# Weight sums for the seven-product down-projection blocks moved from the vector engine to GpSimd, with the vector engine's low-part split reordered

A Trainium2 kernel in raw Bass, reviewed for correctness before it was run.

## The reference

~~~python
import math
import jax, jax.numpy as jnp
from jax import lax
import numpy as np
D_MODEL = 2048
BATCH = 1
SEQ = 256
DEPTH = 2
CHUNK = 64
HEAD_DIM = 64
ROPE_THETA = 10000.0
EPS = 1e-6
NEG_INF = -1e30
A_HEADS = 8
A_BACK = 8
REL_CLIP = 128
A_WIDTH = A_HEADS * HEAD_DIM
B_HEADS = 16
B_KV_HEADS = 2
B_GROUP = B_HEADS // B_KV_HEADS
WINDOW = 128
B_BACK = WINDOW // CHUNK - 1
B_WIDTH = B_HEADS * HEAD_DIM
B_KV_WIDTH = B_KV_HEADS * HEAD_DIM
C_HEADS = 4
C_DIM = HEAD_DIM
C_VDIM = 2 * HEAD_DIM
C_WIDTH = C_HEADS * C_VDIM
Q_BLOCK = 128
MIX_WIDTH = A_WIDTH + B_WIDTH + C_WIDTH
IN_COLS = [A_WIDTH, A_WIDTH, A_WIDTH, B_WIDTH, B_KV_WIDTH, B_KV_WIDTH, C_WIDTH, C_WIDTH, C_WIDTH]
IN_WIDTH = sum(IN_COLS)
D_FF = 4 * D_MODEL
kernel_name = "hybrid_chunk_streaming_encoder"
def rmsnorm(x, g):
    xf = x.astype(jnp.float32)
    y = xf * lax.rsqrt(jnp.mean(xf * xf, axis=-1, keepdims=True) + EPS)
    return (y * g.astype(jnp.float32)).astype(x.dtype)
def rope_tables(seq, dtype):
    inv_freq = 1.0 / (ROPE_THETA ** (jnp.arange(0, HEAD_DIM, 2, dtype=jnp.float32) / HEAD_DIM))
    ang = jnp.arange(seq, dtype=jnp.float32)[:, None] * inv_freq[None, :]
    ang = jnp.concatenate([ang, ang], axis=-1)
    return jnp.cos(ang).astype(dtype), jnp.sin(ang).astype(dtype)
def apply_rope(x, cos, sin):
    shape = (1, x.shape[1]) + (1,) * (x.ndim - 3) + (x.shape[-1],)
    c, s = cos.reshape(shape), sin.reshape(shape)
    half = x.shape[-1] // 2
    rot = jnp.concatenate([-x[..., half:], x[..., :half]], axis=-1)
    return x * c + rot * s
def chunk_band(t, n_back):
    b, s, h, d = t.shape
    nc = s // CHUNK
    tc = t.reshape(b, nc, CHUNK, h, d)
    pad = jnp.pad(tc, ((0, 0), (n_back, 0), (0, 0), (0, 0), (0, 0)))
    return jnp.concatenate([pad[:, j:j + nc] for j in range(n_back + 1)], axis=2)
def band_valid(nc, n_back):
    c = jnp.arange(nc)[:, None]
    j = jnp.arange(n_back + 1)[None, :]
    return jnp.repeat((c - n_back + j) >= 0, CHUNK, axis=1)
def mixer_chunked_relbias(q, k, v, q_g, k_g, rel_bias):
    b, s, h, d = q.shape
    nc = s // CHUNK
    q = rmsnorm(q, q_g)
    k = rmsnorm(k, k_g)
    qc = q.reshape(b, nc, CHUNK, h, d)
    kb = chunk_band(k, A_BACK)
    vb = chunk_band(v, A_BACK)
    scores = jnp.einsum('bnqhd,bnkhd->bnhqk', qc, kb).astype(jnp.float32) * (d ** -0.5)
    band_len = (A_BACK + 1) * CHUNK
    rel = (A_BACK * CHUNK + jnp.arange(CHUNK))[:, None] - jnp.arange(band_len)[None, :]
    idx = jnp.clip(rel, -REL_CLIP, REL_CLIP) + REL_CLIP
    scores = scores + rel_bias.astype(jnp.float32)[:, idx][None, None]
    valid = band_valid(nc, A_BACK)
    scores = jnp.where(valid[None, :, None, None, :], scores, NEG_INF)
    p = jax.nn.softmax(scores, axis=-1)
    out = jnp.einsum('bnhqk,bnkhd->bnqhd', p.astype(v.dtype), vb)
    return out.reshape(b, s, h * d)
def mixer_swa_sinks(q, k, v, q_g, k_g, sinks, cos, sin):
    b, s, h, d = q.shape
    nc = s // CHUNK
    q = apply_rope(rmsnorm(q, q_g), cos, sin)
    k = apply_rope(rmsnorm(k, k_g), cos, sin)
    qc = q.reshape(b, nc, CHUNK, B_KV_HEADS, B_GROUP, d)
    kb = chunk_band(k, B_BACK)
    vb = chunk_band(v, B_BACK)
    scores = jnp.einsum('bnqhgd,bnjhd->bnhgqj', qc, kb).astype(jnp.float32) * (d ** -0.5)
    valid = band_valid(nc, B_BACK)
    scores = jnp.where(valid[None, :, None, None, None, :], scores, NEG_INF)
    sink = jnp.broadcast_to(
        sinks.astype(jnp.float32).reshape(1, 1, B_KV_HEADS, B_GROUP, 1, 1),
        scores.shape[:-1] + (1,))
    p = jax.nn.softmax(jnp.concatenate([scores, sink], axis=-1), axis=-1)[..., :-1]
    out = jnp.einsum('bnhgqj,bnjhd->bnqhgd', p.astype(v.dtype), vb)
    return out.reshape(b, s, h * d)
def mixer_diff(q, k, v, q_g, k_g, lq1, lk1, lq2, lk2, subln_g, lam_init, cos, sin):
    b, s = q.shape[0], q.shape[1]
    q = apply_rope(rmsnorm(q, q_g), cos, sin)
    k = apply_rope(rmsnorm(k, k_g), cos, sin)
    lam = (jnp.exp(jnp.sum(lq1.astype(jnp.float32) * lk1.astype(jnp.float32)))
           - jnp.exp(jnp.sum(lq2.astype(jnp.float32) * lk2.astype(jnp.float32))) + lam_init)
    outs = []
    for i in range(s // Q_BLOCK):
        kend = (i + 1) * Q_BLOCK
        qi = q[:, i * Q_BLOCK:kend]
        ki = k[:, :kend]
        vi = v[:, :kend]
        scores = jnp.einsum('bqhpd,bkhpd->bhpqk', qi, ki).astype(jnp.float32) * (C_DIM ** -0.5)
        q_chunk = (i * Q_BLOCK + jnp.arange(Q_BLOCK)) // CHUNK
        k_chunk = jnp.arange(kend) // CHUNK
        allowed = k_chunk[None, :] <= q_chunk[:, None]
        scores = jnp.where(allowed[None, None, None], scores, NEG_INF)
        p = jax.nn.softmax(scores, axis=-1)
        diff = p[:, :, 0] - lam * p[:, :, 1]
        outs.append(jnp.einsum('bhqk,bkhd->bqhd', diff.astype(v.dtype), vi))
    out = jnp.concatenate(outs, axis=1)
    out = rmsnorm(out, subln_g) * (1.0 - lam_init)
    return out.reshape(b, s, C_WIDTH)
def setup_inputs(seed: int = 0) -> dict:
    key = jax.random.key(seed)
    ks = jax.random.split(key, 20)
    f32 = jnp.float32
    def nrm(k, shape, scale):
        return jax.random.normal(k, shape, f32) * scale
    def gain(k, shape):
        return 1.0 + 0.02 * jax.random.normal(k, shape, f32)
    L = DEPTH
    return {
        "x": jax.random.normal(ks[0], (BATCH, SEQ, D_MODEL), f32),
        "norm1_g": gain(ks[1], (L, D_MODEL)),
        "w_in": nrm(ks[2], (L, D_MODEL, IN_WIDTH), D_MODEL ** -0.5),
        "a_qnorm_g": gain(ks[3], (L, HEAD_DIM)),
        "a_knorm_g": gain(ks[4], (L, HEAD_DIM)),
        "a_rel_bias": nrm(ks[5], (L, A_HEADS, 2 * REL_CLIP + 1), 0.1),
        "b_qnorm_g": gain(ks[6], (L, HEAD_DIM)),
        "b_knorm_g": gain(ks[7], (L, HEAD_DIM)),
        "b_sinks": nrm(ks[8], (L, B_HEADS), 0.5),
        "c_qnorm_g": gain(ks[9], (L, C_DIM)),
        "c_knorm_g": gain(ks[10], (L, C_DIM)),
        "c_lambda_q1": nrm(ks[11], (L, C_DIM), 0.1),
        "c_lambda_k1": nrm(ks[12], (L, C_DIM), 0.1),
        "c_lambda_q2": nrm(ks[13], (L, C_DIM), 0.1),
        "c_lambda_k2": nrm(ks[14], (L, C_DIM), 0.1),
        "c_subln_g": gain(ks[15], (L, C_VDIM)),
        "w_out": nrm(ks[16], (L, MIX_WIDTH, D_MODEL), MIX_WIDTH ** -0.5),
        "norm2_g": gain(ks[17], (L, D_MODEL)),
        "w_up": nrm(ks[18], (L, D_MODEL, D_FF), D_MODEL ** -0.5),
        "w_down": nrm(ks[19], (L, D_FF, D_MODEL), D_FF ** -0.5),
    }
def reference(x, norm1_g, w_in, a_qnorm_g, a_knorm_g, a_rel_bias, b_qnorm_g, b_knorm_g, b_sinks,
              c_qnorm_g, c_knorm_g, c_lambda_q1, c_lambda_k1, c_lambda_q2, c_lambda_k2, c_subln_g,
              w_out, norm2_g, w_up, w_down):
    b, s, _ = x.shape
    cos, sin = rope_tables(s, x.dtype)
    splits = np.cumsum(IN_COLS)[:-1].tolist()
    for l in range(DEPTH):
        h = rmsnorm(x, norm1_g[l])
        proj = h @ w_in[l]
        aq, ak, av, bq, bk, bv, cq, ck, cv = jnp.split(proj, splits, axis=-1)
        out_a = mixer_chunked_relbias(
            aq.reshape(b, s, A_HEADS, HEAD_DIM), ak.reshape(b, s, A_HEADS, HEAD_DIM),
            av.reshape(b, s, A_HEADS, HEAD_DIM), a_qnorm_g[l], a_knorm_g[l], a_rel_bias[l])
        out_b = mixer_swa_sinks(
            bq.reshape(b, s, B_HEADS, HEAD_DIM), bk.reshape(b, s, B_KV_HEADS, HEAD_DIM),
            bv.reshape(b, s, B_KV_HEADS, HEAD_DIM), b_qnorm_g[l], b_knorm_g[l], b_sinks[l], cos, sin)
        lam_init = 0.8 - 0.6 * math.exp(-0.3 * l)
        out_c = mixer_diff(
            cq.reshape(b, s, C_HEADS, 2, C_DIM), ck.reshape(b, s, C_HEADS, 2, C_DIM),
            cv.reshape(b, s, C_HEADS, C_VDIM), c_qnorm_g[l], c_knorm_g[l],
            c_lambda_q1[l], c_lambda_k1[l], c_lambda_q2[l], c_lambda_k2[l], c_subln_g[l],
            lam_init, cos, sin)
        mixed = jnp.concatenate([out_a, out_b, out_c], axis=-1)
        x = x + mixed @ w_out[l]
        h2 = rmsnorm(x, norm2_g[l])
        x = x + jnp.square(jax.nn.relu(h2 @ w_up[l])) @ w_down[l]
    return x
_drawn_inputs = setup_inputs
def setup_inputs(seed=0):
    import zlib
    import numpy as np
    out = dict(_drawn_inputs(seed))
    spreads = {}
    factors = {'norm1_g': 3.223,
     'a_qnorm_g': 8.0,
     'a_knorm_g': 8.0,
     'a_rel_bias': 6.883,
     'b_qnorm_g': 8.0,
     'b_knorm_g': 8.0,
     'b_sinks': 8.0,
     'c_qnorm_g': 5.85,
     'c_knorm_g': 5.398,
     'c_lambda_q1': 4.092,
     'c_lambda_q2': 3.028,
     'c_lambda_k2': 2.67,
     'c_subln_g': 6.217}
    for name, (base, spread) in spreads.items():
        noise = np.random.default_rng([zlib.crc32(name.encode()), seed]).standard_normal(out[name].shape)
        drawn = base * np.exp(spread * noise) if base else spread * noise
        out[name] = __import__('jax').numpy.asarray(drawn.astype(out[name].dtype))
    for name, factor in factors.items():
        out[name] = (out[name] * factor).astype(out[name].dtype)
    return out
~~~

## The kernel before

This version passed the check below.

Parts that the change does not touch are left out, as marked.

~~~python
from contextlib import ExitStack
import concourse.bass as bass
import numpy as np
from concourse import mybir
F32 = mybir.dt.float32
F32R = mybir.dt.float32r
I32 = mybir.dt.int32
ALU = mybir.AluOpType
ACT = mybir.ActivationFunctionType
AX_X = mybir.AxisListType.X
P = 128
D = 2048
SEQ = 256
DEPTH = 2
CHUNK = 64
HD = 64
EPS = 1e-6
MASKED = -8e30
RT = SEQ // P
KT = D // P
IN_W = 4352
D_FF = 4 * D
CW = 512
REL = 128
RB = 2 * REL + 1
EXT = 384
PROJ = [("Cq", 2816, 512), ("Ck", 3328, 512), ("Cv", 3840, 512), ("Bkv", 2560, 256), ("Bq0", 1536, 512),
        ("Bq1", 2048, 512), ("Aq", 0, 512), ("Ak", 512, 512), ("Av", 1024, 512)]
NPROJ = len(PROJ)
UPC = 8
QK = [0, 1, 3, 4, 5, 6, 7]
ROPED = [0, 1, 3, 4, 5]
PU = NPROJ * UPC
PAIRS_CB, PAIRS_A = [6, 7, 2, 3, 4, 5], [0, 1]
OUT = ([(c, k) for c in (0, 1) for k in PAIRS_CB] + [(c, k) for k in PAIRS_A for c in (0, 1)]
       + [(c, k) for c in (2, 3) for k in PAIRS_CB + PAIRS_A])
OUT_LAST = {c: PU + max(i for i, u in enumerate(OUT) if u[0] == c) for c in range(4)}
UP0 = PU + len(OUT)
LOOP0 = UP0 + 32
LOOPS, LOOP_UNITS = 3, 64
DOWN3 = LOOP0 + LOOPS * LOOP_UNITS
UNITS = DOWN3 + 32
AHEAD = 4
RAWS = 8
FIRST_LOADS = 4
CHUNKS = NPROJ + 4 + 4 + 4 * LOOPS + 2
EVICTIONS = [(CHUNKS - 1) // 2, CHUNKS // 2]
LOOP_EVICTIONS = 2
PAIR_UNITS = 32
KPS = 8
SEVEN = (1, 3, 5, 7)
BLOCKS = {b: [kp % 4 for kp in SEVEN if kp // 4 == b] for b in range(2)}
SEVENS = (LOOPS * 2 + 1) * len(SEVEN)
TURN_OUTS = 9
LAYER_OUTS = LOOPS * TURN_OUTS + 4
TAIL = DOWN3 + 2 * KPS
TURNS = LOOPS + 1
SUMMED_UNITS = list(range(55, 83, 2))
SUMMED_PAIR = [LOOP0 + LOOP_UNITS * i + 16 * d + m for i in range(LOOPS) for d in range(2) for m in (0, 8)]
SUMMED_PAIR += [DOWN3, DOWN3 + 8]
SUMMED_UNITS += SUMMED_PAIR
NEGATED_AHEAD = 6
VECTOR_SPLITS = UNITS - len(SUMMED_UNITS)
POOL_SCALES = {61: 6, 69: 7}
JOBS = 32
PAIRS = JOBS // 2
PAIR_AT = {**{25 + 4 * h: h for h in range(4)}, **{49 + 2 * n: 4 + n for n in range(8)}, **{71 + 2 * n: 12 + n for n in range(4)}}
EXPS = {s + 1: n for s, n in PAIR_AT.items()}
SCORES_AT = {s - (7 <= n <= 12 or n == 15): n for s, n in PAIR_AT.items()}
COMBINE = {s + 3: n for s, n in PAIR_AT.items() if n < 4}
WEIGHT = {s + (1 if n == 4 else 2): n for s, n in PAIR_AT.items() if n >= 4}
EXPS_FIRST = [s for s, n in EXPS.items() if n == 4]
FILLS = 28
PROBS_T = {**{s + 5: n for s, n in PAIR_AT.items() if n < 4},
           **{s + 3 + m: 2 * n - 4 + m for s, n in PAIR_AT.items() if n >= 4 for m in range(2)}}
VALUES = {s + (7 if n < 4 else 7 if n == 11 else 5): n for s, n in PAIR_AT.items()}
MIXES = len(VALUES)
POST_C = {46: 0, 50: 1}
T_USE = {**{n + 3: ("x1", 5 + n) for n in range(3)}, 14: ("qk", 0, 0), 15: ("qk", 0, 1), 23: ("qk", 1, 0), 24: ("qk", 1, 1),
         39: ("qk", 3, 0), 46: ("qk", 4, 0), 47: ("qk", 4, 1), 53: ("qk", 5, 0), 55: ("qk", 5, 1), 57: ("mixC", 6),
         59: ("qk", 6, 0), 61: ("qk", 6, 1), 65: ("mixC", 7), 67: ("qk", 7, 0), 69: ("qk", 7, 1)}
for _c in range(4):
    for _n in range(2):
        T_USE[OUT_LAST[_c] + 2 + 2 * _n + (3 if _c == 1 else 0)] = ("x2", 2 * _c + _n)
for _n in range(4):
    T_USE[DOWN3 + 21 + 2 * _n] = ("x1", _n)
T_USE[DOWN3 + 29] = ("x1", 4)
T_STEPS = sorted(T_USE)
T_NUMBER = {s: n for n, s in enumerate(T_STEPS)}
T_USES = len(T_STEPS)
T_BEFORE = 6
PANEL_STEPS = [s for s in T_STEPS if T_USE[s][0] != "qk"]
PANEL_NUMBER = {s: n for n, s in enumerate(PANEL_STEPS)}
PANELS = len(PANEL_STEPS)
PANELS_BEFORE = 5
PANEL_OF_MIX = {T_USE[s][1]: n for n, s in enumerate(PANEL_STEPS) if T_USE[s][0] == "mixC"}
FIRST_X2 = min(n for n, s in enumerate(PANEL_STEPS) if T_USE[s][0] == "x2")
NORM_AT = {11: (0, 1), 13: (0, 0), 20: (1, 1), 22: (1, 0), 38: (3, 0), 45: (4, 0), 46: (4, 1), 52: (5, 0), 54: (5, 1),
           58: (6, 0), 60: (6, 1), 66: (7, 0), 68: (7, 1)}
NORMS = list(NORM_AT.values())
ROPES = [(0, 0), (1, 0), (3, 0), (3, 1), (4, 0), (4, 1), (5, 0), (5, 1)]
STATS_AT = {8 * c + 7 + 1: c for c in QK}
STATS_EARLY = (56, 64)
EARLY_PANELS = [s for s in PANEL_STEPS if s < UPC]
FIRST_HI = {**{s: [s + 3] for s in range(6)}, 6: [9, 10], 7: [11]}
FIRST_SPLITS = {**{s: [s + 2] for s in range(6)}, 6: [8, 9], 7: [10, 11]}
# ... lines 107 to 110 left out
C_ID, C_MASK, C_MASKB, C_COS, C_SIN, CONSTS = 0, 128, 384, 640, 704, 768
# ... lines 112 to 115 left out
CONST_COS = P
CONST_SIN, CONST_MASK, CONST_MASKB = CONST_COS + 64, CONST_COS + 128, CONST_COS + 132
ON_CHIP = CONST_MASKB + 4
BIG = 3.0e38
# ... lines 120 to 126 left out
def encoder(nc, x_in, norm1_g, w_in, a_qnorm_g, a_knorm_g, a_rel_bias, b_qnorm_g, b_knorm_g, b_sinks, c_qnorm_g,
            c_knorm_g, c_lambda_q1, c_lambda_k1, c_lambda_q2, c_lambda_k2, c_subln_g, w_out, norm2_g, w_up, w_down,
            consts, out):
    with ExitStack() as ctx:
        def sb(name, shape, dt=F32):
            return ctx.enter_context(nc.sbuf_tensor(name, shape, dt))
        def sem(name):
            return ctx.enter_context(nc.semaphore(name))
# ... lines 135 to 144 left out
        with ExitStack() as mlp_only:
            def over(name, shape, dt=F32):
                return mlp_only.enter_context(nc.sbuf_tensor(name, shape, dt))
# ... lines 148 to 165 left out
        with ExitStack() as mlp_only:
            row_scale = mlp_only.enter_context(nc.sbuf_tensor("row_scale", [P, SEQ], F32))
        gains = sb("gains", [P, DEPTH, 4, HD])
        with ExitStack() as mlp_only:
            s_raw = mlp_only.enter_context(nc.sbuf_tensor("s_raw", [P, 2, 4, P], F32))
# ... lines 171 to 184 left out
        psum = ctx.enter_context(nc.psum_tensor("psum", [P, 8, CW], F32))
# ... lines 186 to 188 left out
        ext_dram = nc.dram_tensor("ext_bias", (DEPTH, 8, EXT), F32, kind="Internal").ap()
# ... lines 190 to 254 left out
        H_CHUNKS = 16
        class Place:
            def __init__(self, l, i=None):
                self.l, self.i = l, i
            def at(self, per_layer, n, per_turn=0):
                v = self.l * per_layer + n
                return v if self.i is None else v + self.i * per_turn
            def unit(self, u):
                return self.at(UNITS, u, LOOP_UNITS)
            def evictions(self, chunk):
# ... lines 265 to 326 left out
        def pair_at(pl, u):
# ... lines 328 to 330 left out
            return None
        def seven_at(pl, u):
            at = pair_at(pl, u)
            if at is None or at[2] // 2 not in SEVEN:
# ... lines 335 to 337 left out
        def sevens_after(pl, d):
            return pl.l * SEVENS + (2 * pl.i + d + 1) * len(SEVEN)
        def k_blocks(kp):
            return 8 * (kp // 4) + kp % 4, 8 * (kp // 4) + kp % 4 + 4
        def sums_made(pl, s, part, c, k, lag):
# ... lines 343 to 354 left out
        def load_x(eng, k):
            cols = slice(k * 2 * P, (k + 1) * 2 * P)
            eng.dma_start(x[:, :, cols], x_in[0, :, cols].rearrange("(r p) n -> p r n", p=P)).then_inc(x_loaded[k], 16)
        block = ctx.enter_context(nc.Block())
        @block.sync
        def _(sp):
            def raw_is_free(pl, u):
                if is_summed(pl, u - RAWS):
                    sp.wait_ge(*lo_sum_of(pl, u - RAWS))
                    if has_own_lo(pl, u - RAWS):
                        sp.wait_ge(hi_ready, pl.unit(u - RAWS + 1))
                else:
                    sp.wait_ge(split_done, vector_splits(pl.unit(u - RAWS + 1)) + RAWS)
            def load(pl, u, w, width, offset, cols):
                raw_is_free(pl, u)
                sp.dma_start(raw_ring[:, u % RAWS, :, 0:cols],
                             bass.AP(w.tensor, offset, [[width, P], [P * width, 2], [1, cols]])).then_inc(raw_loaded[u % RAWS], 16)
            def load_proj(pl, u, layer):
                chunk, k, cols = proj_or_out(u % UNITS)
# ... lines 374 to 406 left out
            def load_pair(pl, u, turn, d, m):
                raw_is_free(pl, u)
                row = turn * D + k_blocks(m // 2)[m % 2] * P
                sp.dma_start(raw_ring[:, u % RAWS, :, :].rearrange("p j n -> p (j n)"),
                             bass.AP(w_down.tensor, pl.l * (D_FF * D) + row * D + d * 2 * CW, [[D, P], [1, 2 * CW]])).then_inc(raw_loaded[u % RAWS], 16)
            def mlp(pl, s, part, buf, c, k, n):
                u = s + FIRST_LOADS
# ... lines 414 to 451 left out
        def _(pe):
            def unit_is_split(pl, u):
                if is_summed(pl, u):
                    pe.wait_ge(*lo_sum_of(pl, u))
                else:
                    pe.wait_ge(split_done, vector_splits(pl.unit(u + 1)) + RAWS)
            def rows_unit(pl, u, src, kts, chunk, first, last, cols):
                slot, p, bank = u % AHEAD, chunk % 2, banks(chunk)
                if first and chunk:
                    pe.wait_ge(evicted[p], pl.evictions(chunk))
                if first and not chunk:
                    pe.wait_ge(maxed, pl.at(JOBS, 1))
                    pe.wait_ge(pt_copied, pl.at(FILLS, 1))
                pe.wait_ge(hi_ready, pl.unit(u + 1))
                final = pl.l == DEPTH - 1 and u == UNITS - 1
                tiles = [(j, kt, r) for j, kt in enumerate(kts) for r in range(RT)]
# ... lines 468 to 479 left out
            def up_unit(pl, u, k, chunk):
# ... lines 481 to 483 left out
                if k == 0 and pl.i is not None and chunk == 18:
                    pe.wait_ge(pair_out, pl.at(LAYER_OUTS, 9, TURN_OUTS))
                pe.wait_ge(hi_ready, pl.unit(u + 1))
                tiles = [(2 * k + j, f, slot, j) for j in range(2) for f in range(4)]
                for kt, f, w, j in tiles:
# ... lines 489 to 510 left out
            QUARTERS = [(1, 1), (0, 0), (0, 1), (1, 0)]
            def pair_steps(pl, s, d, m):
# ... lines 513 to 521 left out
                else:
                    pe.wait_ge(hi_ready, pl.unit(s + 1))
                    kt = b if half else a
                    for n, (r, h) in enumerate(QUARTERS):
# ... lines 526 to 532 left out
                    mm.then_inc(unit_done, 1)
            def seven_products(pl, s, d, kp, a, b):
                i, first, last = SEVEN.index(kp), kp == SEVEN[0], kp == KPS - 1
                _, number = seven_at(pl, s)
                if d == 0:
                    pe.wait_ge(s_done, pl.l * 2 * TURNS + 2 * pl.i + kp // 4 + 1)
                if first and d == 0:
                    pe.wait_ge(evicted[0], pl.evictions(18))
# ... lines 541 to 543 left out
                def own():
                    if first and d == 1:
                        pe.wait_ge(totals_out, pl.l * TURNS + pl.i + 1)
                    pe.wait_ge(hi_ready, pl.unit(s + 1))
                    three(psum[:, 0, :], h_tile(a, 0), w_tile(s, 0), first, lambda: unit_is_split(pl, s))
                    three(psum[:, 1, :], s_tile(0), w_tile(s, 1), first).then_inc(unit_done, 2 if swap else 1)
                def quarters():
                    pe.wait_ge(hi_ready, pl.unit(s + 2))
                    mm = three(quarter(0, 0), h_tile(b, 0), w_tile(s + 1, 0), False, lambda: unit_is_split(pl, s + 1))
                    if last:
# ... lines 554 to 565 left out
                products = [(quarter(1, 0), h_tile(b, 1), 2, False), (psum[:, 2, :], s_tile(1), 1, first), (psum[:, 3, :], s_tile(2), 0, first)]
                pe.wait_ge(t_hi_ready, number + 1)
                if last:
                    bank, of, t, _ = products.pop(0)
                    mm = three(bank, of, [t_hi[:, t, :], t_lo[:, t, :]], False, lambda: pe.wait_ge(t_lo_ready, number + 1))
                    mm.then_inc(pair_done, 1)
                for bank, (a_hi, a_lo), t, start in products:
                    pe.matmul(bank, a_hi, t_hi[:, t, :], start=start, stop=False, skip_group_check=True)
                    pe.matmul(bank, a_lo, t_hi[:, t, :], start=False, stop=False, skip_group_check=True)
                pe.wait_ge(t_lo_ready, number + 1)
                for bank, (a_hi, a_lo), t, start in products:
                    mm = pe.matmul(bank, a_hi, t_lo[:, t, :], start=False, stop=True, skip_group_check=True)
# ... lines 578 to 587 left out
            def use_t(pl, s):
                use = T_USE[s]
                if use[0] == "qk":
                    c = use[1]
                    pe.wait_ge(normed, pl.at(len(NORMS), NORMS.index(use[1:]) + 1))
                    if c == 3:
                        blocks = [head_sq[:, r * SEQ + g * P:r * SEQ + (g + 1) * P] for g in range(2) for r in range(RT)]
# ... lines 595 to 708 left out
            def mlp(pl, s, part, buf, c, k, n):
# ... lines 710 to 727 left out
                else:
                    if k == 0 and c == 2:
                        pe.wait_ge(pair_out, pl.l * LAYER_OUTS + LOOPS * TURN_OUTS + 2)
                    if k == 0 and c == 3:
                        pe.wait_ge(totals_out, (pl.l + 1) * TURNS)
# ... lines 733 to 754 left out
        def _(act):
            def split_hi(pl, u, cols=CW):
                act.wait_ge(raw_loaded[u % RAWS], pl.at(16 * UNITS // RAWS, 16 * (u // RAWS + 1), 16 * LOOP_UNITS // RAWS))
                act.wait_ge(unit_done, pl.unit(u + 1))
                seven = seven_at(pl, u)
                if seven is not None and seven[0] == 0:
                    act.wait_ge(t1_ready, seven[1] + 1)
                act.copy(w_hi[:, u % AHEAD, :, 0:cols], raw_ring[:, u % RAWS, :, 0:cols]).then_inc(hi_ready, 1)
                if seven is not None and seven[0] == 1:
                    act.wait_ge(t_raw_ready, seven[1] + 1)
                    if seven[1]:
                        act.wait_ge(sevens_done, seven[1])
                    act.copy(t_hi[:, :, :], t_raw[:, :, :]).then_inc(t_hi_ready, 1)
                if is_summed(pl, u) and not has_own_lo(pl, u):
                    act.activation(w_lo[:, u % AHEAD, :, :], raw_ring[:, u % RAWS, :, :], ACT.Copy, scale=-1.0).then_inc(lo_negated, 1)
            def negate_ahead(pl, u):
                act.wait_ge(raw_loaded[u % RAWS], pl.at(16 * UNITS // RAWS, 16 * (u // RAWS + 1), 16 * LOOP_UNITS // RAWS))
                layer, v = divmod(pl.unit(u), UNITS)
                n = SUMMED_PAIR.index(v)
                if n or layer:
                    act.wait_ge(unit_done, (layer if n else layer - 1) * UNITS + SUMMED_PAIR[n - 1] + 1 + AHEAD)
                act.activation(lo_own[:, :, :], raw_ring[:, u % RAWS, :, :], ACT.Copy, scale=-1.0).then_inc(lo_negated, 1)
            def hi_of_panel(pl, s, n=None):
                if n is None:
# ... lines 779 to 787 left out
            def square_x(pl, which, c, count, waits):
                for s, v in waits:
                    act.wait_ge(s, v)
                for r in range(RT):
                    if count is not None or r:
                        act.wait_ge(x_squared, r if count is None else count + r)
                    act.activation(junk, x[:, r, c * CW:(c + 1) * CW], ACT.Square,
                                   accum_out=x_sums[:, which, r, c:c + 1]).then_inc(x_squared, 1)
            def evict_proj(pl, c):
                name, _, cols = PROJ[c]
                p, bank = c % 2, banks(c)
                act.wait_ge(unit_done, pl.unit(8 * c + 8 + AHEAD))
                if c == 0:
                    act.wait_ge(rstd_ready, pl.at(2, 1))
# ... lines 802 to 884 left out
            def activations(pl, s, part, c, k, n):
                if part == "up" and k == UPC - 1:
                    act.wait_ge(unit_done, pl.unit(s + 1 + AHEAD))
                    act.copy(mlp_t[c % 2][:, :].rearrange("p (f q) -> p f q", f=4), up_banks(n)[:, :, SEQ:2 * SEQ]).then_inc(lo_out, 1)
                late = late_chunk(s, part, c, k, 1)
# ... lines 890 to 903 left out
                    negate_ahead(pl, s + NEGATED_AHEAD)
                if pl.l < DEPTH - 1 or s + AHEAD < UNITS:
                    split_hi(pl, s + AHEAD)
                activations(pl, s, part, c, k, n)
                if s in EXPS_X2:
                    cc = EXPS_X2[s]
                    square_x(pl, 1, cc, pl.at(16, 8 + 2 * cc), [(evicted[(NPROJ + cc) % 2], pl.evictions(NPROJ + cc) + 1)])
                if s in EXPS_X1_LATE and used(pl, s):
                    cc = EXPS_X1_LATE[s]
                    m = CHUNKS - 4 + cc
                    square_x(pl, 0, cc, pl.at(16, 16 + 2 * cc), [(x_summed, pl.l + 1) if cc < 2 else (evicted[m % 2], pl.evictions(m) + 1)])
            def tables():
                act.wait_ge(ext_ready, 1)
                act.dma_start(ext_dram.rearrange("l h n -> (l h) n"), rel_rows[:, 0:EXT]).then_inc(ext_stored, 16)
                act.wait_ge(lam_dot, 1)
                act.activation(lam[:, :], lam[:, :], ACT.Exp).then_inc(lam_exp, 1)
            act.dma_start(const[:, 0:P], consts[:, C_ID:C_ID + P]).then_inc(ident_loaded, 16)
            act.sem_inc(pv_copied, 1)
            start = Place(0)
            for n in range(2):
                hi_of_panel(start, None, n)
                split_hi(start, n)
            split_hi(start, 2)
            for l in range(DEPTH):
                layer_steps(act, l, mix, mlp)
        @block.vector
        def _(dve):
            links = [0]
            def link(ins):
                links[0] += 1
                ins.then_inc(dve_chain, 1)
                dve.wait_ge(dve_chain, links[0])
            def split_lo(pl, u, cols=CW, then=None):
                after = seven_at(pl, u + 1)
                if after is not None and after[0] == 0:
                    first_sums(pl, u + 1)
                if then is not None:
                    then()
                seven = seven_at(pl, u)
                if seven is not None and seven[0] == 0:
                    dve.wait_ge(t2_ready, seven[1] + 1)
                    dve.tensor_tensor(t_raw[:, 2, :], raw_ring[:, (u + 1) % RAWS, 0, :], t_raw[:, 1, :], ALU.subtract).then_inc(t_raw_ready, 1)
                dve.wait_ge(hi_ready, pl.unit(u + 1))
                dve.tensor_tensor(w_lo[:, u % AHEAD, :, 0:cols], raw_ring[:, u % RAWS, :, 0:cols],
                                  w_hi[:, u % AHEAD, :, 0:cols].bitcast(F32), ALU.subtract).then_inc(split_done, 1)
                if after is not None and after[0] == 0:
                    dve.wait_ge(t1_ready, after[1] + 1)
                    dve.tensor_tensor(t_raw[:, 1, :], raw_ring[:, (u + 2) % RAWS, 1, :], raw_ring[:, (u + 1) % RAWS, 1, :],
                                      ALU.subtract).then_inc(t2_ready, 1)
                if seven is not None and seven[0] == 1:
                    if pair_at(pl, u)[1:] == (1, 2 * SEVEN[0] + 1):
                        take_totals(pl, pair_at(pl, u)[0])
                    dve.wait_ge(t_hi_ready, seven[1] + 1)
                    dve.tensor_tensor(t_lo[:, :, :], t_raw[:, :, :], t_hi[:, :, :].bitcast(F32), ALU.subtract).then_inc(t_lo_ready, 1)
            def first_sums(pl, u):
                for v in (u, u + 1):
                    dve.wait_ge(raw_loaded[v % RAWS], pl.at(16 * UNITS // RAWS, 16 * (v // RAWS + 1), 16 * LOOP_UNITS // RAWS))
                number = seven_at(pl, u)[1]
                if number:
                    dve.wait_ge(t_lo_ready, number)
                b11, b12, b22 = raw_ring[:, u % RAWS, 0, :], raw_ring[:, u % RAWS, 1, :], raw_ring[:, (u + 1) % RAWS, 1, :]
                dve.tensor_tensor(t_raw[:, 0, :], b22, b12, ALU.subtract)
                dve.tensor_tensor(b12, b12, b11, ALU.subtract).then_inc(t1_ready, 1)
            def token_sums(b):
                own, _, nb = s_places(b)
                fs = slice(own.start - 8 * b, own.stop - 8 * b, own.step)
                a1, a2 = (t[:, :].rearrange("p (f q) -> p f q", f=4)[:, fs, :] for t in mlp_t)
                a11, a21, a12, a22 = a1[:, :, 0:P], a1[:, :, P:2 * P], a2[:, :, 0:P], a2[:, :, P:2 * P]
                out = [s_raw[:, 0:nb, n, :] for n in range(4)]
                link(dve.tensor_tensor(out[0], a21, a22, ALU.add))
                dve.tensor_tensor(out[2], a11, a21, ALU.subtract)
                link(dve.tensor_tensor(out[1], out[0], a11, ALU.subtract))
                dve.tensor_tensor(out[3], a12, out[1], ALU.subtract).then_inc(s_raw_ready, 1)
            def token_lo(b, count):
                _, where, nb = s_places(b)
                dve.wait_ge(s_hi_ready, count + 1)
                dve.tensor_tensor(s_lo[:, where, :, :], s_raw[:, 0:nb, :, :], s_hi[:, where, :, :].bitcast(F32), ALU.subtract).then_inc(s_done, 1)
            def quarter_x(r, h, d):
                return x[:, r, (2 * d + h) * CW:(2 * d + h + 1) * CW]
            def take_quarters(pl, s, d, which):
                for n in which:
                    if n == 0:
                        dve.wait_ge(unit_done, pl.unit(s + 1 + AHEAD))
                    else:
                        dve.wait_ge(pair_done, pl.at(LOOPS * 6 + 3, 3 * d + n, 6))
                    r, h = [(1, 1), (0, 0), (0, 1), (1, 0)][n]
                    v = quarter_x(r, h, d)
                    dve.tensor_tensor(v, psum[:, 4 + n, :], v, ALU.add).then_inc(pair_out, 1)
            def take_totals(pl, turn):
                dve.wait_ge(sevens_done, pl.l * SEVENS + (2 * turn + 1) * len(SEVEN))
                if turn == 0:
                    dve.tensor_copy(totals[:, :, :], psum[:, 0:4, :]).then_inc(totals_out, 1)
                else:
                    dve.tensor_tensor(totals[:, :, :], psum[:, 0:4, :], totals[:, :, :], ALU.add).then_inc(totals_out, 1)
            def add_sums(q, d, n):
                q1, q5, q6, q7 = (q[:, g, :] for g in range(4))
# ... lines 1000 to 1050 left out
            def panel_lo(pl, s, n=None):
# ... lines 1052 to 1059 left out
                dve.tensor_tensor(lo[:, 2 * k:2 * k + 2, :], panel[:, slot, :, :], hi[:, 2 * k:2 * k + 2, :].bitcast(F32),
                                  ALU.subtract).then_inc(panel_done, 1)
            def row_norm(pl, which):
                dve.wait_ge(x_squared, pl.at(16, 8 if which == 0 else 16))
# ... lines 1064 to 1079 left out
            def rope(pl, c):
# ... lines 1081 to 1085 left out
                dve.wait_ge(rope_ready, pl.l + 1)
                dve.wait_ge(summed, pl.at(len(QK), QK.index(c) + 1))
                dve.tensor_tensor(b_r[:, :, lo], a_r[:, :, hi], table(rope_s, 0, half), ALU.mult)
                link(dve.tensor_tensor(b_r[:, :, hi], a_r[:, :, lo], table(rope_s, half, half), ALU.mult))
# ... lines 1090 to 1092 left out
            def head_norm(pl, c, r):
                dve.wait_ge(head_rstd, pl.at(len(QK), QK.index(c) + 1))
                if c in ROPED and (c, r) in ROPES:
                    dve.wait_ge(roped, pl.at(len(ROPES), ROPES.index((c, 1 if c == 3 else r)) + 1))
                if c == 3:
                    for r in range(RT):
# ... lines 1099 to 1135 left out
            def copy_probs(pl, f):
                dve.wait_ge(pt_ready, pl.at(FILLS, f + 1))
                cols = slice(0, width(2 * f if f < 4 else f + 4))
                dve.tensor_copy(probs_t[:, f % 3, cols], ps_p[:, cols]).then_inc(pt_copied, 1)
            def post_c(pl, part):
                if part == 0:
# ... lines 1142 to 1166 left out
            def pair_lo(pl, n):
                dve.wait_ge(pair_hi, pl.at(PAIRS - 4, n - 3))
                dve.tensor_tensor(ht[1][:, n % 12, :], ps_v[:, 0:SEQ], ht[0][:, n % 12, :].bitcast(F32), ALU.subtract).then_inc(pv_copied, 1)
            def add_out(pl, s):
                c = [c for c in range(4) if OUT_LAST[c] == s][0]
                n, p = NPROJ + c, (NPROJ + c) % 2
                dve.wait_ge(unit_done, pl.unit(s + 1 + AHEAD))
                dve.wait_ge(evicted[p], pl.evictions(n))
                v = x[:, :, c * CW:(c + 1) * CW]
# ... lines 1176 to 1243 left out
            def mlp(pl, s, part, buf, c, k, n):
# ... lines 1245 to 1268 left out
                if part == "down" and k == UPC - 1:
                    p = n % 2
                    final = pl.l == DEPTH - 1 and s == UNITS - 1
                    if not final:
                        dve.wait_ge(unit_done, pl.unit(s + 1 + AHEAD))
                    dve.wait_ge(evicted[p], pl.evictions(n))
                    for r in range(RT):
# ... lines 1276 to 1278 left out
                        if final and r == 1:
                            last.then_inc(row0_out, 1)
                            dve.wait_ge(unit_done, pl.unit(s + 1 + AHEAD))
                        last = dve.tensor_tensor(v, acc[:, 2 * p + r, :], v, ALU.add)
                    last.then_inc(evicted[p], 1)
                if s == UNITS - 1 and more:
                    split_lo(pl, s + AHEAD)
                if part == "up" and k == UPC - 1:
                    v = mlp_t[c % 2][:, :].rearrange("p (f q) -> p f q", f=4)
                    dve.wait_ge(lo_out, pl.at(H_CHUNKS, (c + 1) + (0 if s < LOOP0 else 4), 4))
                    dve.tensor_tensor(v, up_banks(n)[:, :, 0:SEQ], v, ALU.add).then_inc(evicted[n % 2], 1)
                late = late_chunk(s, part, c, k, 0)
# ... lines 1291 to 1305 left out
                if late is not None:
# ... lines 1307 to 1309 left out
                    dve.tensor_tensor(ht[1][:, v, :].rearrange("p k n -> p (k n)"), mlp_t[q % 2][:, :],
                                      ht[0][:, v, :].bitcast(F32).rearrange("p k n -> p (k n)"), ALU.subtract).then_inc(h_done, 1)
                if s in PANEL_NUMBER and used(pl, s):
                    panel_v(pl, s)
# ... lines 1314 to 1361 left out
        def _(pool):
            links = [0]
            def link(ins):
                links[0] += 1
                ins.then_inc(pool_chain, 1)
                pool.wait_ge(pool_chain, links[0])
            def load_rotation():
                pool.dma_start(const[:, CONST_COS:CONST_MASK], consts[:, C_COS:CONSTS]).then_inc(cos_loaded, 16)
                for n, g in enumerate((c_qnorm_g, c_knorm_g, b_knorm_g, b_qnorm_g)):
                    pool.dma_start(gains[:, :, n, :], bass.AP(g.tensor, 0, [[0, P], [HD, DEPTH], [1, HD]])).then_inc(gains_loaded, 16)
            def load_small():
                pool.dma_start(rel_rows[:, 0:RB], a_rel_bias.rearrange("l h n -> (l h) n")).then_inc(rel_loaded, 16)
                for n, g in enumerate((c_lambda_q1, c_lambda_k1, c_lambda_q2, c_lambda_k2)):
                    pool.dma_start(lam_in[:, n * P:(n + 1) * P], bass.AP(g.tensor, 0, [[0, P], [1, P]])).then_inc(lam_loaded, 16)
                for g, row in ((a_qnorm_g, R_AQ), (a_knorm_g, R_AK)):
                    pool.dma_start(rows[row:row + DEPTH, :].rearrange("l (t d) -> l t d", t=2),
                                   bass.AP(g.tensor, 0, [[HD, DEPTH], [0, 2], [1, HD]])).then_inc(rows_loaded, 16)
                pool.dma_start(rows[R_SUB:R_SUB + DEPTH, :], c_subln_g).then_inc(rows_loaded, 16)
                pool.dma_start(rows[R_G2:R_G2 + DEPTH * KT, :], norm2_g.rearrange("l (k p) -> (l k) p", p=P)).then_inc(rows_loaded, 16)
                pool.dma_start(par[:, :, SINK:SINK + 16],
                               bass.AP(b_sinks.tensor, 0, [[0, P], [16, DEPTH], [1, 16]])).then_inc(misc_loaded, 16)
# ... lines 1383 to 1387 left out
                        own = gains[:, l, t, lo:lo + half].unsqueeze(1).to_broadcast([P, RT, half])
                        other = gains[:, l, t, half - lo:HD - lo].unsqueeze(1).to_broadcast([P, RT, half])
                        pool.tensor_tensor(rope_c[:, t, :, lo:lo + half], cos, own, ALU.mult)
                        last = pool.tensor_tensor(rope_s[:, t, :, lo:lo + half], sin, other, ALU.mult)
                link(last)
                pool.sem_inc(rope_ready, 1)
            def rsqrt(dst, sq, n, scale, row=0):
                v = small[:, row, 0:n]
                link(pool.tensor_scalar(v, sq, scale, EPS, ALU.mult, ALU.add))
                return pool.tensor_tensor(dst, v, minus_half[:, 0:n], ALU.pow)
            def head_scale(l, c):
                n = 4 if c == 3 else 16
                pool.wait_ge(summed, Place(l).at(len(QK), QK.index(c) + 1))
                rsqrt(small[:, 8, 0:n], small[:, 5, 0:n], n, 1.0 / HD).then_inc(head_rstd, 1)
            def chunk(l, c):
                heads = 2 if c == 3 else 8
                n = RT * heads * HD
                pl = Place(l)
                v = head_in[:, 0:n]
                t = {0: 0, 1: 1, 3: 2, 4: 3, 5: 3}[c]
                half = HD // 2
                a = v.rearrange("p (r h d) -> p r h d", r=RT, h=heads)
                b = head_sq[:, 0:n].rearrange("p (r h d) -> p r h d", r=RT, h=heads)
                def table(rope, r, lo, m):
                    return rope[:, t, r, lo:lo + m].unsqueeze(1).to_broadcast([P, heads, m])
                for r in range(1 if c < 2 else RT):
                    lo, hi = slice(0, half), slice(half, HD)
                    a_r, b_r = a[:, r], b[:, r]
                    pool.tensor_tensor(b_r[:, :, lo], a_r[:, :, hi], table(rope_s, r, 0, half), ALU.mult)
                    link(pool.tensor_tensor(b_r[:, :, hi], a_r[:, :, lo], table(rope_s, r, half, half), ALU.mult))
                    link(pool.tensor_tensor(a_r, a_r, table(rope_c, r, 0, HD), ALU.mult))
                    pool.tensor_tensor(a_r[:, :, lo], a_r[:, :, lo], b_r[:, :, lo], ALU.subtract)
                    pool.tensor_tensor(a_r[:, :, hi], a_r[:, :, hi], b_r[:, :, hi], ALU.add).then_inc(roped, 1)
            pool.memset(minus_half[:, :], -0.5)
            pool.wait_ge(x_loaded[3], 16)
            load_rotation()
            pool.wait_ge(cos_loaded, 16)
            pool.wait_ge(gains_loaded, 16 * 4)
            for l in range(DEPTH):
                if l:
                    pool.wait_ge(s_done, l * 2 * TURNS)
                rope_tables(l)
                pl = Place(l)
                pool.wait_ge(row_total, pl.l + 1)
                rsqrt(rstd[:, 0, :], small[:, 4, 0:RT], RT, 1.0 / D).then_inc(rstd_ready, 1)
                if l == 0:
                    load_small()
                for c in ROPED:
                    if c == 5:
                        pool.wait_ge(c_summed, pl.l + 1)
                        rsqrt(small[:, 7, 0:8], small[:, 6, 0:8], 8, 1.0 / P, 2).then_inc(c_rstd, 1)
                    head_scale(l, c)
                    chunk(l, c)
                for n, u in enumerate(SUMMED_UNITS):
                    if u in POOL_SCALES:
                        head_scale(l, POOL_SCALES[u])
                    pool.wait_ge(lo_negated, pl.at(len(SUMMED_UNITS), n + 1))
                    pool.dma_start(lo_of(pl, u), raw_ring[:, u % RAWS, :, :],
                                   accum_op=ALU.add).then_inc(lo_sum_of(pl, u)[0], 16)
_INS = ["x", "norm1_g", "w_in", "a_qnorm_g", "a_knorm_g", "a_rel_bias", "b_qnorm_g", "b_knorm_g", "b_sinks", "c_qnorm_g",
        "c_knorm_g", "c_lambda_q1", "c_lambda_k1", "c_lambda_q2", "c_lambda_k2", "c_subln_g", "w_out", "norm2_g", "w_up",
        "w_down"]
def _constants():
    c = np.zeros((P, CONSTS), np.float32)
    c[:, C_ID:C_ID + P] = np.eye(P, dtype=np.float32)
    row = np.arange(P)[:, None] // CHUNK + 2
    col = np.arange(SEQ)[None, :] // CHUNK
    c[:, C_MASK:C_MASK + SEQ] = np.where(col <= row, 0.0, MASKED)
    c[:, C_MASKB:C_MASKB + SEQ] = np.where((col <= row) & (col >= row - 1), 0.0, MASKED)
    inv = (np.float32(1.0) / (np.float32(10000.0) ** (np.arange(0, HD, 2, dtype=np.float32) / np.float32(HD)))).astype(np.float32)
    ang = np.arange(SEQ, dtype=np.float32)[:, None] * inv[None, :]
    half = HD // 2
    for r in range(RT):
        c[:, C_COS + r * half:C_COS + (r + 1) * half] = np.cos(ang[r * P:(r + 1) * P])
        c[:, C_SIN + r * half:C_SIN + (r + 1) * half] = np.sin(ang[r * P:(r + 1) * P])
    return c
def kernel(**inputs):
    import concourse.bacc as _bacc
    from concourse.bass_utils import run_bass_kernel_spmd as _run
    nc = _bacc.Bacc("TRN2", target_bir_lowering=False, num_devices=1)
    arrays, args = {}, []
    for name in _INS + ["consts"]:
        a = np.ascontiguousarray(_constants() if name == "consts" else inputs[name])
        arrays[f"in_{name}_dram"] = a
        args.append(nc.dram_tensor(f"in_{name}_dram", a.shape, mybir.dt.from_np(a.dtype), kind="ExternalInput").ap())
    args.append(nc.dram_tensor("out_0_dram", (1, SEQ, D), F32, kind="ExternalOutput").ap())
    encoder(nc, *args)
    r = _run(nc, [arrays], core_ids=[0])
    return r.results[0]["out_0_dram"]
~~~

## The change

The down projection multiplies some block pairs with seven products in place of eight, which needs four differences of raw weight blocks. The change takes those differences off the vector engine, which is busy with low-part splits and PSUM evictions, and gives them to GpSimd in a new `weight_sums`. GpSimd issues them in the order of the steps at which they become possible, interleaved with its accumulate DMAs. On the vector engine the `w_lo` split now comes before the optional `then()` work, so the matmuls get their operands sooner.

~~~diff
--- before.py
+++ after.py
@@ -59,8 +59,10 @@
 SUMMED_PAIR = [LOOP0 + LOOP_UNITS * i + 16 * d + m for i in range(LOOPS) for d in range(2) for m in (0, 8)]
 SUMMED_PAIR += [DOWN3, DOWN3 + 8]
 SUMMED_UNITS += SUMMED_PAIR
 NEGATED_AHEAD = 6
+SUMS_AHEAD = 7
+SEVEN_UNITS = [LOOP0 + LOOP_UNITS * i + 16 * d + 2 * kp for i in range(LOOPS + 1) for d in range(2 if i < LOOPS else 1) for kp in SEVEN]
 VECTOR_SPLITS = UNITS - len(SUMMED_UNITS)
 POOL_SCALES = {61: 6, 69: 7}
 JOBS = 32
 PAIRS = JOBS // 2
@@ -933,38 +935,21 @@
                 links[0] += 1
                 ins.then_inc(dve_chain, 1)
                 dve.wait_ge(dve_chain, links[0])
             def split_lo(pl, u, cols=CW, then=None):
-                after = seven_at(pl, u + 1)
-                if after is not None and after[0] == 0:
-                    first_sums(pl, u + 1)
+                seven = seven_at(pl, u)
+                dve.wait_ge(hi_ready, pl.unit(u + 1))
+                if seven is not None:
+                    dve.wait_ge(t_raw_ready if seven[0] else t2_ready, seven[1] + 1)
+                dve.tensor_tensor(w_lo[:, u % AHEAD, :, 0:cols], raw_ring[:, u % RAWS, :, 0:cols],
+                                  w_hi[:, u % AHEAD, :, 0:cols].bitcast(F32), ALU.subtract).then_inc(split_done, 1)
                 if then is not None:
                     then()
-                seven = seven_at(pl, u)
-                if seven is not None and seven[0] == 0:
-                    dve.wait_ge(t2_ready, seven[1] + 1)
-                    dve.tensor_tensor(t_raw[:, 2, :], raw_ring[:, (u + 1) % RAWS, 0, :], t_raw[:, 1, :], ALU.subtract).then_inc(t_raw_ready, 1)
-                dve.wait_ge(hi_ready, pl.unit(u + 1))
-                dve.tensor_tensor(w_lo[:, u % AHEAD, :, 0:cols], raw_ring[:, u % RAWS, :, 0:cols],
-                                  w_hi[:, u % AHEAD, :, 0:cols].bitcast(F32), ALU.subtract).then_inc(split_done, 1)
-                if after is not None and after[0] == 0:
-                    dve.wait_ge(t1_ready, after[1] + 1)
-                    dve.tensor_tensor(t_raw[:, 1, :], raw_ring[:, (u + 2) % RAWS, 1, :], raw_ring[:, (u + 1) % RAWS, 1, :],
-                                      ALU.subtract).then_inc(t2_ready, 1)
                 if seven is not None and seven[0] == 1:
                     if pair_at(pl, u)[1:] == (1, 2 * SEVEN[0] + 1):
                         take_totals(pl, pair_at(pl, u)[0])
                     dve.wait_ge(t_hi_ready, seven[1] + 1)
                     dve.tensor_tensor(t_lo[:, :, :], t_raw[:, :, :], t_hi[:, :, :].bitcast(F32), ALU.subtract).then_inc(t_lo_ready, 1)
-            def first_sums(pl, u):
-                for v in (u, u + 1):
-                    dve.wait_ge(raw_loaded[v % RAWS], pl.at(16 * UNITS // RAWS, 16 * (v // RAWS + 1), 16 * LOOP_UNITS // RAWS))
-                number = seven_at(pl, u)[1]
-                if number:
-                    dve.wait_ge(t_lo_ready, number)
-                b11, b12, b22 = raw_ring[:, u % RAWS, 0, :], raw_ring[:, u % RAWS, 1, :], raw_ring[:, (u + 1) % RAWS, 1, :]
-                dve.tensor_tensor(t_raw[:, 0, :], b22, b12, ALU.subtract)
-                dve.tensor_tensor(b12, b12, b11, ALU.subtract).then_inc(t1_ready, 1)
             def token_sums(b):
                 own, _, nb = s_places(b)
                 fs = slice(own.start - 8 * b, own.stop - 8 * b, own.step)
                 a1, a2 = (t[:, :].rearrange("p (f q) -> p f q", f=4)[:, fs, :] for t in mlp_t)
@@ -1417,8 +1402,22 @@
                     link(pool.tensor_tensor(b_r[:, :, hi], a_r[:, :, lo], table(rope_s, r, half, half), ALU.mult))
                     link(pool.tensor_tensor(a_r, a_r, table(rope_c, r, 0, HD), ALU.mult))
                     pool.tensor_tensor(a_r[:, :, lo], a_r[:, :, lo], b_r[:, :, lo], ALU.subtract)
                     pool.tensor_tensor(a_r[:, :, hi], a_r[:, :, hi], b_r[:, :, hi], ALU.add).then_inc(roped, 1)
+            def weight_sums(pl, u):
+                number = seven_at(pl, u)[1]
+                for v in (u, u + 1):
+                    pool.wait_ge(raw_loaded[v % RAWS], pl.at(16 * UNITS // RAWS, 16 * (v // RAWS + 1)))
+                b11, b12 = raw_ring[:, u % RAWS, 0, :], raw_ring[:, u % RAWS, 1, :]
+                b21, b22 = raw_ring[:, (u + 1) % RAWS, 0, :], raw_ring[:, (u + 1) % RAWS, 1, :]
+                if number:
+                    pool.wait_ge(t_lo_ready, number)
+                pool.tensor_tensor(t_raw[:, 0, :], b22, b12, ALU.subtract)
+                pool.tensor_tensor(b12, b12, b11, ALU.subtract).then_inc(t1_ready, 1)
+                pool.wait_ge(t1_ready, number + 1)
+                pool.tensor_tensor(t_raw[:, 1, :], b22, b12, ALU.subtract).then_inc(t2_ready, 1)
+                pool.wait_ge(t2_ready, number + 1)
+                pool.tensor_tensor(t_raw[:, 2, :], b21, t_raw[:, 1, :], ALU.subtract).then_inc(t_raw_ready, 1)
             pool.memset(minus_half[:, :], -0.5)
             pool.wait_ge(x_loaded[3], 16)
             load_rotation()
             pool.wait_ge(cos_loaded, 16)
@@ -1437,12 +1436,15 @@
                         pool.wait_ge(c_summed, pl.l + 1)
                         rsqrt(small[:, 7, 0:8], small[:, 6, 0:8], 8, 1.0 / P, 2).then_inc(c_rstd, 1)
                     head_scale(l, c)
                     chunk(l, c)
-                for n, u in enumerate(SUMMED_UNITS):
+                for _, u in sorted([(v - NEGATED_AHEAD, v) for v in SUMMED_UNITS] + [(v - SUMS_AHEAD, v) for v in SEVEN_UNITS]):
+                    if u in SEVEN_UNITS:
+                        weight_sums(pl, u)
+                        continue
                     if u in POOL_SCALES:
                         head_scale(l, POOL_SCALES[u])
-                    pool.wait_ge(lo_negated, pl.at(len(SUMMED_UNITS), n + 1))
+                    pool.wait_ge(lo_negated, pl.at(len(SUMMED_UNITS), SUMMED_UNITS.index(u) + 1))
                     pool.dma_start(lo_of(pl, u), raw_ring[:, u % RAWS, :, :],
                                    accum_op=ALU.add).then_inc(lo_sum_of(pl, u)[0], 16)
 _INS = ["x", "norm1_g", "w_in", "a_qnorm_g", "a_knorm_g", "a_rel_bias", "b_qnorm_g", "b_knorm_g", "b_sinks", "c_qnorm_g",
         "c_knorm_g", "c_lambda_q1", "c_lambda_k1", "c_lambda_q2", "c_lambda_k2", "c_subln_g", "w_out", "norm2_g", "w_up",
~~~

## The check

The check is the build for the chip, then a run in the instruction-level simulator with its race detector on. The run must end, and the outputs must be finite and agree with the reference within bounds. The ways it can end:

A. it passes
B. a data race: two accesses to the same memory (SBUF, PSUM or DRAM) that nothing orders, a PSUM bank conflict among them
C. a semaphore race: a wait that different increments can meet, or an increment or clear that is not ordered with a wait and can change what the wait sees
D. deadlock or hang: instructions wait on each other for ever, whether the build finds the cycle, the simulator stops, or the run times out
E. NaN or inf turns up in an output or on the way
F. wrong values: finite, but they differ from the reference by more than the check allows
G. a read of memory that was never written or still holds another tile's data, or an access out of bounds
H. the build refuses the kernel: no space, an operand or instruction that the hardware rules do not allow, or a check of the builder such as low-precision accumulation
I. the chip stops the program with an error

## The review, before the run

**Reuse of raw slots (highest risk).** GpSimd now reads slots `u` and `u+1` and overwrites `b12` in place.
- It first waits for `raw_loaded` of both units. With UNITS = 360 and RAWS = 8 the layer term is 720, and `v` is absolute, so `16 * (v // RAWS + 1)` needs no turn term.
- SP reloads a slot after `split_done`. The split of `u` now waits for `t2_ready`, after the last read of slot `u`. The split of `u+1` waits for `t_raw_ready`, after the read of `b21`. Both reloads are ordered.
- ACT copies slot `u` only after `t1_ready`. DVE reads it after `hi_ready`, so the in-place write reaches both in order.

**`t_raw`.** GpSimd waits for `t_lo_ready` at `number` before it rewrites the buffer. That increment follows DVE's read, which follows ACT's `t_hi` copy. ACT reads after `t_raw_ready`. The read-after-write steps inside `weight_sums` wait on `t1_ready` and `t2_ready`. The first subtraction has no increment of its own and relies on in-order completion, as `roped` already does in `chunk`.

**Write after read on GpSimd.** `t_raw[:, 0, :]` reads `b12`, and the next instruction overwrites it with no wait. The Trainium skill's "GPSIMD Engine Reference" warns about partitions that a different core wrote. Here both instructions use the same partitions, so on the chip each core runs its share in sequence. DVE ran the same pair without a wait before.

**Semaphores.** `t1_ready`, `t2_ready` and `t_raw_ready` now have GpSimd as their single producer in the code shown. The next increment of each sits behind `t_lo_ready`, which follows all waits on the old value. SEVEN_UNITS has (3·2+1)·4 = 28 entries, equal to SEVENS. The sort is ascending, so numbers come in order.

**`lo_negated`.** SUMMED_UNITS ascends: 55 to 81 is 14 entries, then 136. So `SUMMED_UNITS.index(u) + 1` equals the old `n + 1`. Summed units sit at m = 0 and 8, seven units at 2, 6, 10 and 14, so the lists are disjoint.

**Deadlock through GpSimd's order.** With s0 the start of a pair, the keys are -6 (summed), -5, -1, +2 (summed), +3, +7, then +10 for the next pair.
- A seven unit `u` needs `t_lo_ready` of the previous one, at `u-4` or earlier. That one is made at DVE step (u-4)+1-4 = u-7, exactly its key.
- A summed pair unit needs the negation at ACT step u-6, also its key.
- ACT needs `t1_ready` only at step u-4, and raw `u+1` can load after the split of `u-7`, at DVE step u-11. Nothing waits on a later step.

**First sums of a layer.** The `t_lo_ready` wait does not hold these back, so `t_raw` can be written earlier than before. GpSimd still comes after the negation of unit 136 (ACT step 130) and the load of unit 139 (the split of 131, DVE step 127). The x2 panel steps end by about 110, so memory shared with the mixer should be free. The allocation itself is not visible.

**`then()` after the split (least trusted).** The split at step s waits for `hi_ready` of s+4, and ACT gives that only after unit s is done. If unit s needed something from `then()` of the same step, this would hang. The `then` callers are not shown. The likely work is `take_quarters`: quarter (1,1) after unit s0+13 and the others by s0+15. PE needs those banks again at unit s0+16, so no cycle appears. A take at step s0+16 would close one.

**Index helper.** `seven_at` is called with an absolute unit and `i` unset. `lo_of` and `lo_sum_of` were already called so. A `pair_at` built on `pl.unit(u)` would handle this.

**Numerics, shapes and engine rules.** The four differences are the same fp32 expressions. Operands are [128, 512] in SBUF, with no PSUM on GpSimd.

A 79%, B 6%, C 2%, D 8%, E 1%, F 1%, G 1%, H 2%, I 0%.
Forecast: A.

## The result

The version passed the check. It also gave the right result on a Trainium2 chip.

## An earlier try

An earlier version of this change failed with a data race:

~~~text
RaceCondition: Single-core race (core 0)
WRITE(raw_ring) without proper synchronization with prior op READ(raw_ring) which is Pool instruction #113, but this WRITE is only synchronized with Pool instructions through #112. The current op is SDMA packets on HWDGE queue of SP (qSPDynamicHW) engines 0,1,2,3,4,5,6,7,8,9,10,11,12,13,14,15 (#160 on engine 0).
Prior Instruction I-20791 :  PL TensorTensor wait:S[t1_ready]>=1 out=[dt.float32@t_raw_set+512:[[1536, 128], [1, 512]]] in=[dt.float32@raw_ring_set+3584:[[8192, 128], [1, 512]], dt.float32@raw_ring_set+2560:[[8192, 128], [1, 512]]] op=AluOpType.subtract  update:S[t2_ready]++1
Current Instruction I-363 :  SP DMACopy wait:S[split_done]>=132 out=[dt.float32@raw_ring_set+2048:[[8192, 128], [1, 1024]]] in=[dt.float32@in_w_down_dram_set+2359296:[[2048, 128], [1, 1024]]] queue=qSPDynamicHW mode=Copy oob_is_err=True cce_op=AluOpType.bypass single_packet=False ant_dge_precooked=True  update:S[raw_loaded2]+=16
~~~

From that version to this one:

~~~diff
--- before.py
+++ after.py
@@ -932,20 +932,20 @@
         def _(dve):
             links = [0]
             def link(ins):
                 links[0] += 1
                 ins.then_inc(dve_chain, 1)
                 dve.wait_ge(dve_chain, links[0])
             def split_lo(pl, u, cols=CW, then=None):
                 seven = seven_at(pl, u)
                 dve.wait_ge(hi_ready, pl.unit(u + 1))
-                if seven is not None and seven[0] == 1:
-                    dve.wait_ge(t_raw_ready, seven[1] + 1)
+                if seven is not None:
+                    dve.wait_ge(t_raw_ready if seven[0] else t2_ready, seven[1] + 1)
                 dve.tensor_tensor(w_lo[:, u % AHEAD, :, 0:cols], raw_ring[:, u % RAWS, :, 0:cols],
                                   w_hi[:, u % AHEAD, :, 0:cols].bitcast(F32), ALU.subtract).then_inc(split_done, 1)
                 if then is not None:
                     then()
                 if seven is not None and seven[0] == 1:
                     if pair_at(pl, u)[1:] == (1, 2 * SEVEN[0] + 1):
                         take_totals(pl, pair_at(pl, u)[0])
                     dve.wait_ge(t_hi_ready, seven[1] + 1)
                     dve.tensor_tensor(t_lo[:, :, :], t_raw[:, :, :], t_hi[:, :, :].bitcast(F32), ALU.subtract).then_inc(t_lo_ready, 1)
~~~

## Which parts matter

Each of these was run through the same check:

- the change without its part at lines 958 to 966 (from `def first_sums(pl, u):`) of the kernel before: passed the check

## Why

**Raw slots.** This is the place an earlier try decides. Among the sums, slot `u` is read last by `t_raw[:, 1, :] = b22 - b12`, which increments `t2_ready`. Slot `u+1` is read last among them by `t_raw[:, 2, :] = b21 - t_raw[:, 1, :]`, which increments `t_raw_ready`. Both reads are now on GpSimd, while SP reloads these slots on `split_done`, which DVE increments.

In the version before the change, the sums ran on DVE ahead of the splits in question, so program order covered the reads. After the move only semaphores can do it.

The earlier try waited for `t_raw_ready` at the second split and for nothing directly from GpSimd at the first. The tool text can be counted out:
- Each partition row holds 8 slots of 1024 floats, so `raw_ring_set+2560` is the second half of slot 2 and `+3584` that of slot 3.
- The wait `S[t1_ready]>=1` fixes number 0. The first entry of `SEVEN_UNITS` is LOOP0 + 2 = 138, and 138 % 8 = 2.
- The current DMA writes slot 2 from row 2359296 / 2048 = 1152, which is block 9. That is unit 146 (m = 10), eight units later.
- Its wait `S[split_done]>=132` is 139 units less 15 summed ones, plus RAWS: the split of 138.

GpSimd `#112` was covered because ACT waits for `t1_ready` before it copies `w_hi`, DVE waits for `hi_ready`, and SP waits for `split_done`. `#113`, the `t2_ready` subtraction, was outside that chain.

The repair widens the condition to `if seven is not None:` and makes the wait `dve.wait_ge(t_raw_ready if seven[0] else t2_ready, seven[1] + 1)`. It puts GpSimd's last read of each slot before the increment that frees it. Dropping the `t_raw_ready` half would by the code expose `b21` in the same way, since ACT increments `hi_ready` before it waits for `t_raw_ready`; not run.

**`t_raw`.** `pool.wait_ge(t_lo_ready, number)` holds the next write until DVE has read the buffer, and DVE's read follows ACT's copy through `t_hi_ready`. Without that wait GpSimd could overwrite sums still being read; not run.

**Inside `weight_sums`.** The waits on `t1_ready` and `t2_ready` order each result before the subtraction that reads it. `b12` is read and then overwritten with no wait between. Both instructions use the same partitions, so on the chip each core meets its own share in order; the version before passed with the same pair on DVE, also without a wait.

**Counts.** SEVEN_UNITS has 24 + 4 = 28 entries, equal to SEVENS. `SUMMED_UNITS.index(u) + 1` equals the old `n + 1`, because the list ascends and is disjoint from SEVEN_UNITS.

**Progress.** In code order, GpSimd's `t_lo_ready` wait for unit `u` stands at key u-7. The increment it needs comes at the latest with the split of u-3, which DVE makes at step u-7. DVE's new wait for `t2_ready` comes later, at step u-4. So the `t_lo_ready` wait does not make DVE wait for sums that need a later DVE step.

**The part left out.** Keeping the body of `first_sums` also passed. Nothing calls it any more, so deleting it is tidying and carries none of the result.

**Not settled.** No run isolates moving `then()` behind the split, the value of SUMS_AHEAD, or any memory `t_raw` may share with other phases, since the allocation is not shown. The pass shows only that they work together.

## On a chip

This version also gave the right result on a Trainium2 chip, so that is not open for the run made. A correct run does not by itself prove every ordering: the unwaited overwrite of `b12` rests on the Trainium skill's page "GPSIMD Engine Reference", which says each core handles its own 16 partitions and takes up the next instruction after its share of the last. Whether the move saves time is shown by nothing, and the skill's "SBUF — State Buffer" page says a VectorE instruction with two SBUF inputs contends with a GpSimd instruction that reads SBUF.

## The review in hindsight

The forecast was right, and the step that decided it came first: "The split of `u` now waits for `t2_ready`, after the last read of slot `u`. The split of `u+1` waits for `t_raw_ready`, after the read of `b21`." That pairs GpSimd's last read of each slot with the increment that frees it. The earlier try failed exactly where the first of those waits was missing.

One place was thin. The progress count covered GpSimd's `t_lo_ready` wait and ACT's `t1_ready` wait, but did not work out DVE's own new waits on `t2_ready` and `t_raw_ready`. It closed with "Nothing waits on a later step". For them the claim holds, since DVE waits at steps u-4 and u-3 and the waits in `weight_sums` need DVE only up to step u-7, but these were the waits the change had added on DVE.

The place named least trusted, `then()` after the split, gave no trouble. The callers are not shown, so the caution was fair.

## What to carry to other kernels

When reads of a shared buffer move to another engine, list each engine's last read of every slot and find the semaphore path from that read to the write that reuses the slot. A path from an earlier instruction of the same engine is not enough: in the earlier try the order reached GpSimd `#112` and the race was with `#113`. Where one multi-step computation frees its slots at different steps, check that the reuse of each slot is ordered after the increment of that slot's own last reader in the computation, as `t2_ready` and `t_raw_ready` do here, besides the reads of the other engines.
